# A change to a kernel

A Trainium2 kernel in raw Bass. Each change is traced through the code before it is run; then its result is given, and at the end why.

## The inputs

From the reference program:

~~~python
D_MODEL = 1024
BATCH = 1
SEQ = 512
DEPTH = 2
CTX_LEN = 256
GRID_W = 64
HEAD_DIM = 64
Q_BLOCK = 128
ROPE_BASE = 10000.0
EPS = 1e-6
NEG_INF = -1e30
WIN = 128
A_HEADS = 8
A_KV_HEADS = 2
A_GROUP = A_HEADS // A_KV_HEADS
B_HEADS = 4
B_NOPE = 64
B_ROPE = 32
B_V = 64
B_Q_RANK = 256
B_KV_RANK = 128
C_HEADS = 4
C_DH = 32
C_V = 2 * C_DH
A_WIDTH = A_HEADS * HEAD_DIM
B_WIDTH = B_HEADS * B_V
C_WIDTH = C_HEADS * C_V
MIX_WIDTH = A_WIDTH + B_WIDTH + C_WIDTH
IN_SPLITS = (A_HEADS * HEAD_DIM, A_KV_HEADS * HEAD_DIM, A_KV_HEADS * HEAD_DIM,
             B_Q_RANK, B_KV_RANK, B_ROPE,
             C_HEADS * 2 * C_DH, C_HEADS * 2 * C_DH, C_HEADS * C_V)
IN_WIDTH = sum(IN_SPLITS)
N_EXPERTS = 16
EC_FACTOR = 2
D_EXPERT = 512
kernel_name = "hybrid_parallel_heads_diffusion_block"
_drawn_inputs = setup_inputs
def setup_inputs(seed: int = 0) -> dict:
    key = jax.random.key(seed)
    ks = jax.random.split(key, 25)
    def nrm(k, shape, s):
        return jax.random.normal(k, shape, jnp.float32) * s
    def gain(k, shape):
        return 1.0 + nrm(k, shape, 0.02)
    return {
        "x": nrm(ks[0], (BATCH, SEQ, D_MODEL), 1.0),
        "c": nrm(ks[1], (BATCH, D_MODEL), 1.0),
        "ctx": nrm(ks[2], (BATCH, CTX_LEN, D_MODEL), 1.0),
        "c_ctx": nrm(ks[3], (D_MODEL,), 1.0),
        "norm1": gain(ks[4], (DEPTH, D_MODEL)),
        "norm2": gain(ks[5], (DEPTH, D_MODEL)),
        "w_ada": nrm(ks[6], (DEPTH, D_MODEL, 6 * D_MODEL), 0.5 * D_MODEL ** -0.5),
        "b_ada": nrm(ks[7], (DEPTH, 6 * D_MODEL), 0.02),
        "w_in": nrm(ks[8], (DEPTH, D_MODEL, IN_WIDTH), D_MODEL ** -0.5),
        "sink": nrm(ks[9], (DEPTH, A_HEADS), 0.5),
        "mla_q_norm": gain(ks[10], (DEPTH, B_Q_RANK)),
        "w_uq": nrm(ks[11], (DEPTH, B_Q_RANK, B_HEADS * (B_NOPE + B_ROPE)), B_Q_RANK ** -0.5),
        "mla_kv_norm": gain(ks[12], (DEPTH, B_KV_RANK)),
        "w_ukv": nrm(ks[13], (DEPTH, B_KV_RANK, B_HEADS * (B_NOPE + B_V)), B_KV_RANK ** -0.5),
        "lam_q1": nrm(ks[14], (DEPTH, C_DH), 0.1),
        "lam_k1": nrm(ks[15], (DEPTH, C_DH), 0.1),
        "lam_q2": nrm(ks[16], (DEPTH, C_DH), 0.1),
        "lam_k2": nrm(ks[17], (DEPTH, C_DH), 0.1),
        "diff_norm": gain(ks[18], (DEPTH, C_V)),
        "w_out": nrm(ks[19], (DEPTH, MIX_WIDTH, D_MODEL), MIX_WIDTH ** -0.5),
        "w_router": nrm(ks[20], (DEPTH, D_MODEL, N_EXPERTS), D_MODEL ** -0.5),
        "w_gate": nrm(ks[21], (DEPTH, N_EXPERTS, D_MODEL, D_EXPERT), D_MODEL ** -0.5),
        "w_up": nrm(ks[22], (DEPTH, N_EXPERTS, D_MODEL, D_EXPERT), D_MODEL ** -0.5),
        "w_down": nrm(ks[23], (DEPTH, N_EXPERTS, D_EXPERT, D_MODEL), D_EXPERT ** -0.5),
        "final_norm": gain(ks[24], (D_MODEL,)),
    }
def setup_inputs(seed=0):
    import zlib
    import numpy as np
    out = dict(_drawn_inputs(seed))
    spreads = {}
    factors = {'norm1': 8.0,
     'norm2': 6.01,
     'sink': 8.0,
     'mla_q_norm': 8.0,
     'mla_kv_norm': 8.0,
     'lam_q1': 8.0,
     'lam_k1': 7.033,
     'lam_q2': 5.636,
     'lam_k2': 3.757,
     'diff_norm': 8.0,
     'final_norm': 2.85}
    for name, (base, spread) in spreads.items():
        noise = np.random.default_rng([zlib.crc32(name.encode()), seed]).standard_normal(out[name].shape)
        drawn = base * np.exp(spread * noise) if base else spread * noise
        out[name] = jnp.asarray(drawn.astype(out[name].dtype))
    for name, factor in factors.items():
        out[name] = (out[name] * factor).astype(out[name].dtype)
    return out
~~~

## The kernel

This version passes the check below. Parts that the changes do not touch are left out, as marked.

~~~python
from contextlib import ExitStack
import numpy as np
import concourse.bass as bass
from concourse import mybir
F32 = mybir.dt.float32
U32 = mybir.dt.uint32
ALU = mybir.AluOpType
ACT = mybir.ActivationFunctionType
AX_X = mybir.AxisListType.X
P = 128
D = 1024
KT = D // P
SEQ, CTX = 512, 256
TOK = SEQ + CTX
LT, CT = SEQ // P, CTX // P
NT = LT + CT
# ... lines 17 to 29 left out
NE, FE = 16, 512
CAP_L, CAP_C = 2 * SEQ // NE, 2 * CTX // NE
# ... lines 32 to 47 left out
def shape_constants():
# ... lines 49 to 56 left out
    for c0, s0, rot in ((K_CA, K_SA, HD), (K_CB, K_SB, B_ROPE)):
        nf = rot // 4
        inv = (np.float32(ROPE_BASE) ** (-np.arange(nf, dtype=np.float32) / np.float32(nf))).astype(np.float32)
        for t in range(LT):
            tok = t * P + np.arange(P)
            for axis, pos in enumerate((tok // GRID_W, tok % GRID_W)):
# ... lines 63 to 65 left out
                k[:, c0 + o:c0 + o + 2 * nf] = np.concatenate([cos, cos], 1)
# ... lines 67 to 70 left out
def nq(l):
    return NT if l < DEPTH - 1 else LT
# ... lines 73 to 82 left out
class Steps:
    def __init__(self, eng, sem):
        self.eng, self.sem, self.base, self.n = eng, sem, 0, 0
    def did(self, ins):
        ins.then_inc(self.sem, 1)
        self.n += 1
        self.eng.wait_ge(self.sem, self.base + self.n)
def key_tiles(l, qi, kind):
    if qi >= LT:
        lat = []
    elif kind == "A":
        lat = list(range(max(0, qi - 1), min(LT - 1, qi + 1) + 1))
    else:
        lat = list(range(LT))
    c0 = SEQ - P * len(lat)
    return [(t, c0 + P * n) for n, t in enumerate(lat)] + [(LT + c, SEQ + P * c) for c in range(CT)]
def act_share(n):
    return min(4, n - 1)
def keys_only(l, t):
    return l == DEPTH - 1 and t >= LT
# ... lines 103 to 109 left out
MAIN = [(l, t, ch) for l in range(DEPTH) for t in range(NT) for ch in range(NCH)]
SMALL = [(l, t, u) for l in range(DEPTH) for t in range(NT) for u in small_uses(l, t)]
# ... lines 112 to 117 left out
def tile_before(l, t, k=1):
    n = l * NT + t - k
    return n // NT, n % NT
# ... lines 121 to 134 left out
def build(nc, x, c, ctx_in, c_ctx, norm1, norm2, w_ada, b_ada, w_in, sink, q_norm, w_uq, kv_norm, w_ukv,
# ... lines 136 to 142 left out
    x_s = nc.dram_tensor("x_s", (TOK, D), F32).ap()
    h2_s = nc.dram_tensor("h2_s", (TOK, D), F32).ap()
# ... lines 145 to 147 left out
    store = sb("store", NBLK * TOK + TOK + 2 * 2 * TOK)
# ... lines 149 to 180 left out
    qk_t = store[:, 0:NBLK * TOK].rearrange("p (b t) -> p b t", b=NBLK)
    o = NBLK * TOK
    va = store[:, o:o + TOK].rearrange("p (t n) -> p t n", t=NT)
    vb = store[:, o + TOK:o + 3 * TOK].rearrange("p (t n) -> p t n", t=NT)
    vc = store[:, o + 3 * TOK:o + 5 * TOK].rearrange("p (t n) -> p t n", t=NT)
# ... lines 186 to 199 left out
    pw = TOK + 8
    prob = [work[:, n * pw:(n + 1) * pw] for n in range(3)]
    o = 3 * pw
    prob_t = [work[:, o + n * TOK:o + (n + 1) * TOK].rearrange("p (b t) -> p b t", b=NT) for n in range(4)]
    o += 4 * TOK
# ... lines 205 to 211 left out
    rtop = work[:, 3 * D + 64:3 * D + 64 + TOK]
    sval = work[:, 4 * D:4 * D + P]
    sidx_f = work[:, 4 * D + P:4 * D + 2 * P]
    sidx = work[:, 4 * D + 2 * P:4 * D + 3 * P].bitcast(U32)
    tmpo = work[:, 5 * D:5 * D + 512]
    fgain = work[:, 0:D]
    fx = [work[:, (1 + t) * D:(2 + t) * D] for t in range(LT)]
# ... lines 219 to 236 left out
    fgain_in, fx_in = sem("fgain_in"), [sem(f"fx_in{t}") for t in range(LT)]
# ... lines 238 to 245 left out
    sumsq, ms_done, rstd_done, xhat, t1_mm, h_done = (
        sem("sumsq"), sem("ms_done"), sem("rstd_done"), sem("xhat"), sem("t1_mm"), sem("h_done"))
# ... lines 248 to 256 left out
    wo_mm, xo_done, lg_mm, rmax_done, rexp_done, aff_done, at_mm, at_ev = (
        sem("wo_mm"), sem("xo_done"), sem("lg_mm"), sem("rmax_done"), sem("rexp_done"), sem("aff_done"),
        sem("at_mm"), sem("at_ev"))
# ... lines 260 to 271 left out
    def tile_no(l, t):
        return l * NT + t
    def step_no(l, qi, j):
        return (l * NT + qi) * NS + j
    def item_no(l, qi, i):
        return (l * NT + qi) * NI + i
# ... lines 278 to 288 left out
    ATT = [(l, qi) for l in range(DEPTH) for qi in range(nq(l))]
# ... lines 290 to 306 left out
    with nc.Block() as block:
        @block.sync
        def _(sp):
# ... lines 310 to 318 left out
            def freed(item):
# ... lines 320 to 322 left out
                elif kind == "in":
                    sp.wait_ge(main_mm, main_count(l, NT - 1, n))
                elif kind == "out":
                    sp.wait_ge(wo_mm, 2 * tile_no(l, nq(l) - 1) + n + 1)
# ... lines 327 to 381 left out
            for n, (kind, half_, dst, landed, _, _) in enumerate(PAIR_SLOTS):
                if kind == "u":
                    sp.wait_ge(pv_mm, pair_no(DEPTH - 1, LT - 1, NI - 1) + 1)
# ... lines 385 to 398 left out
            for t in range(LT):
                sp.dma_start(fx[t], x_s[t * P:(t + 1) * P, :]).then_inc(fx_in[t], 16)
            for t in range(LT):
                sp.wait_ge(out_done, t + 1)
                sp.dma_start(out[0, t * P:(t + 1) * P, :], fx[t]).then_inc(out_stored, 16)
            sp.wait_ge(out_stored, 16 * LT)
        @block.gpsimd
        def _(pool):
# ... lines 407 to 449 left out
            def tile_rows(l, t):
                if l:
                    return x_s[t * P:(t + 1) * P, :]
                return x[0, t * P:(t + 1) * P, :] if t < LT else ctx_in[0, (t - LT) * P:(t - LT + 1) * P, :]
            norms = 0
            for l in range(DEPTH):
# ... lines 456 to 460 left out
                else:
                    pool.wait_ge(o_ev, pair_no(0, NT - 1, NI - 1) + 1)
                    projection_weights(l)
                    modulation_columns(l, 0)
                for t in range(NT + 1):
                    if t < NT:
                        if l and t == 0:
                            pool.wait_ge(scattered, 16 * NE)
                        if norms + t >= 2:
                            pool.wait_ge(xhat, norms + t - 1)
                            load_x(l, t)
                        if norms + t:
                            norm_power(norms + t)
                    if t >= 1:
                        n = tile_no(l, t - 1)
# ... lines 476 to 478 left out
                norms += NT
                pool.wait_ge(zeroed, 3)
                pool.wait_ge(small_ev, small_count(l, NT - 1))
                def pad_queries(qi):
# ... lines 483 to 487 left out
                    cols = slice(qi * P, (qi + 1) * P)
                    for k in range(2):
                        own.did(pool.tensor_copy(z[64 * k:64 * k + 64, 4 * k:4 * k + 4, :],
                                                 qk_t[64 * k:64 * k + 64, B_AQ:B_AQ + 4, cols]))
                    for r in range(4):
                        last = pool.tensor_copy(z[32 * r:32 * r + 32, 8 + r:16:4, :],
                                                qk_t[32 * r:32 * r + 32, B_CQ:B_CQ + 2, cols])
                        if r < 3:
                            own.did(last)
                    last.then_inc(qz_done, 1)
                pad_queries(0)
                for qi in range(nq(l)):
                    g = ATT.index((l, qi))
                    if qi + 1 < nq(l):
# ... lines 502 to 516 left out
                for t in range(nq(l) + 1):
                    g = tile_no(l, t)
                    if t < nq(l):
                        pool.wait_ge(xhat, norms + max(0, t - 1))
# ... lines 521 to 523 left out
                    if t >= 1:
                        g = tile_no(l, t - 1)
# ... lines 526 to 528 left out
                        norm_power(norms + t - 1)
                        pool.wait_ge(xhat, norms + t)
                        pool.dma_start(h2_s[(t - 1) * P:t * P, :], hx[:]).then_inc(h2_stored, 16)
                norms += nq(l)
                pool.wait_ge(wo_mm, 2 * tile_no(l, nq(l) - 1) + 2)
                pool.dma_start(g2[0:CAP_L, :], mod_s[l, 0, 5 * D:6 * D].partition_broadcast(CAP_L)).then_inc(g2_in, 16)
                more, i = (CAP_C, 1) if nq(l) > LT else (CAP_L, 0)
                pool.dma_start(g2[CAP_L:CAP_L + more, :],
                               mod_s[l, i, 5 * D:6 * D].partition_broadcast(more)).then_inc(g2_in, 16)
                pool.wait_ge(h2_stored, 16 * (tile_no(l, nq(l) - 1) + 1))
                pool.wait_ge(xs_stored, 16 * (tile_no(l, nq(l) - 1) + 1))
                pool.wait_ge(gi_done, l + 1)
                rows = CAP_L + (CAP_C if nq(l) > LT else 0)
# ... lines 542 to 577 left out
            def gather(p):
                ic = ix[:, 2 * p:2 * p + 1]
                pool.tensor_copy(ic, gidx[:, p:p + 1])
                own.did(pool.tensor_copy(ix[0:CAP_L, 2 * p + 1:2 * p + 2], gidx[0:CAP_L, PAIRS + p:PAIRS + p + 1]))
# ... lines 582 to 585 left out
            def scatter(p):
                for h in range(2):
                    pool.wait_ge(y_done, PAIR_BASE + p + 1)
                    pool.wait_ge(scattered, 16 * (PAIR_BASE + 2 * p + h))
                    pool.indirect_dma_start(
                        out=x_s[:, :],
                        out_offset=bass.IndirectOffsetOnAxis(ap=ix[0:CAP_L, 2 * p + h:2 * p + h + 1], axis=0),
                        in_=y[p % 2][CAP_L * h:CAP_L * (h + 1), :], in_offset=None, compute_op=ALU.add
# ... lines 594 to 600 left out
            for t in range(LT):
# ... lines 602 to 604 left out
        def _(act):
# ... lines 606 to 617 left out
            norms = 0
            for l in range(DEPTH):
                def square(t):
                    wait_x(act, tile_no(l, t))
                    if norms + t >= 2:
                        act.wait_ge(ms_done, norms + t - 1)
                    if norms + t >= 1:
                        act.wait_ge(xhat, norms + t)
                        act.wait_ge(t1_mm, norms + t)
                    if l and t == 0:
                        act.wait_ge(h2_stored, 16 * tile_no(0, NT))
                    act.activation(hx[:], xt[:, (t % 2) * D:(t % 2 + 1) * D], ACT.Square,
                                   accum_out=ss[:, (norms + t) % 2:(norms + t) % 2 + 1]).then_inc(sumsq, 1)
                def main_evacuate(t, ch):
                    n = tile_no(l, t)
# ... lines 633 to 659 left out
                def squares2(t):
                    n = tile_no(l, t)
# ... lines 662 to 670 left out
                def small_evacuate(t, u):
                    if u not in small_uses(l, t):
                        return
                    n = tile_no(l, t)
                    act.wait_ge(small_mm, small_count(l, t, u))
                    src = ps[:, 6 + u % 2, :]
                    cols = slice(t * P, (t + 1) * P)
# ... lines 678 to 703 left out
                for t in range(NT + 1):
                    if t + 1 < NT:
                        square(t + 1)
                    for ch in range(NCH):
                        if t < NT:
# ... lines 709 to 718 left out
                        if t < NT and ch == 3:
                            squares2(t)
                norms += NT
                def softmax(s):
# ... lines 723 to 726 left out
                    c0, c1 = kt[0][1], TOK + (kind == "A")
# ... lines 728 to 732 left out
                    act.activation(prob[n % 3][:, c0:c1], bank(2 * (n % 2), 2)[:, c0:c1], ACT.Exp,
                                   bias=negm[:, j:j + 1], scale=scale,
                                   accum_out=sums[:, j:j + 1]).then_inc(exp_done, 1)
                seq = [(l, qi, j) for qi in range(nq(l)) for j in range(NS)]
# ... lines 737 to 750 left out
                    if n >= 2:
                        act.wait_ge(back_mm, n - 1)
                    act.copy(ov[n % 2], ps[:, 6, 0:P]).then_inc(ov_ev, 1)
                softmax(seq[0])
                softmax(seq[1])
                for k, s in enumerate(seq):
                    _, qi, j = s
                    kind = STEPS[j][0]
                    if k + 2 < len(seq) and kind == "C":
                        softmax(seq[k + 2])
                    if LASTSTEP[j]:
                        i = item_no(l, qi, ITEM[j])
                        nb = act_share(len(key_tiles(l, qi, kind)))
                        act.wait_ge(t_mm, i + 1)
                        if i >= 4:
                            act.wait_ge(pv_mm, i // 2 - 1)
                        act.copy(prob_t[i % 4][:, 0:nb, :],
                                 bank(4)[:, 0:nb * P].rearrange("p (b t) -> p b t", b=nb)).then_inc(pta_ev, 1)
                    if k + 2 < len(seq) and kind != "C":
                        softmax(seq[k + 2])
                    if LASTSTEP[j] and ITEM[j] % 2 == 0:
                        values_evacuate(pair_behind(l, qi, ITEM[j], 1))
                    if qi and LASTSTEP[j] and ITEM[j] == OT_AFTER:
                        output_half(qi - 1)
                    n = ada_sum_at(l, qi, j)
                    if n is not None:
                        ada_evacuate(n)
                values_evacuate((nq(l) - 1, NI - 2))
                output_half(nq(l) - 1)
                def square_o(t):
                    n = norms + t
                    act.wait_ge(xo_done, tile_no(l, t) + 1)
                    act.wait_ge(ms_done, n - 1)
                    act.wait_ge(t1_mm, n)
                    if t:
                        act.wait_ge(h2_stored, 16 * tile_no(l, t))
                    act.activation(hx[:], xt[:, (t % 2) * D:(t % 2 + 1) * D], ACT.Square,
                                   accum_out=ss[:, n % 2:n % 2 + 1]).then_inc(sumsq, 1)
                def router_exp(t):
                    act.wait_ge(rmax_done, tile_no(l, t) + 1)
                    act.activation(aff_e, ps[:, 6, 0:NE], ACT.Exp, bias=rmx, accum_out=rsum).then_inc(rexp_done, 1)
                def affinity_store(t):
# ... lines 793 to 802 stand in the diff
                if l:
                    act.wait_ge(y_done, NE)
                if l == DEPTH - 1:
                    act.copy(gval[0:CAP_L, 0:PAIRS], ps[0:CAP_L, 6, 0:NE:2])
                    act.copy(gval[CAP_L:P, 0:PAIRS], ps[CAP_L:P, 6, 1:NE:2]).then_inc(gv_done, 1)
                    break
                act.copy(gval[0:rows, :], ps[0:rows, 6, 0:NE]).then_inc(gv_done, 1)
                def step(n, b, first):
                    if b < NE:
                        act.wait_ge(gate_mm, n + 1)
                        if not (l == 0 and first and b == 0):
                            act.wait_ge(hid_done, n)
                        act.activation(sg[0:rows, :], ps[0:rows, 2, :], ACT.Silu).then_inc(silu_done, 1)
                    if not first or b >= 1:
                        act.wait_ge(hidt_mm, n)
                        if not (l == 0 and first and b < 3):
                            act.wait_ge(down_mm, n - 2)
                        act.copy(hid_t[(b - 1) % 2][:, :, 0:rows],
                                 ps[:, 4, 0:4 * rows].rearrange("p (k t) -> p k t", k=4)).then_inc(hidt_ev, 1)
                for e in range(LOOP_E):
                    step(l * NE + e, e, True)
                with act.Fori(0, (NE - LOOP_E) // BODY) as it:
                    for b in range(BODY):
                        step(BODY * it + (l * NE + LOOP_E + b), LOOP_E + b, False)
                step(l * NE + NE, NE, False)
            with act.Fori(0, PAIRS // 2) as it:
                for b in range(2):
                    n = 2 * it + (PAIR_BASE + b)
                    act.wait_ge(gate_mm, n + 1)
                    act.wait_ge(hid_done, n)
                    act.activation(sg, ps[:, 2, :], ACT.Silu).then_inc(silu_done, 1)
                    act.wait_ge(hidt_mm, n + 1)
                    act.wait_ge(down_mm, n - 1)
                    act.copy(hid_t[b], ps[:, 4, :].rearrange("p (k t) -> p k t", k=4)).then_inc(hidt_ev, 1)
            act.wait_ge(xgt_ev, PAIR_BASE + PAIRS)
            for t in range(LT):
                act.wait_ge(fx_in[t], 16)
                if t:
                    act.wait_ge(fss_done, t)
                act.activation(bank(0, 2), fx[t], ACT.Square, accum_out=fss[:, t:t + 1]).then_inc(fss_done, 1)
        @block.vector
        def _(dve):
            own = Steps(dve, dve_did)
            dve.wait_ge(csil_e, 1)
            own.did(dve.tensor_scalar(ctmp[:, 16:32], ctmp[:, 16:32], 1.0, None, ALU.add))
            own.did(dve.reciprocal(ctmp[:, 32:48], ctmp[:, 16:32]))
# ... lines 849 to 857 left out
            def lambda_products(l):
# ... lines 859 to 861 left out
                own.did(dve.tensor_tensor(q[:, 0:4:2, :], q[:, 0:4:2, :], q[:, 1:4:2, :], ALU.mult))
                dve.tensor_reduce(s[:, 0:2], q[:, 0:4:2, :], AX_X, ALU.add).then_inc(lam_p, 1)
                dve.wait_ge(lam_e, l + 1)
                own.did(dve.tensor_tensor(s[:, 4:5], s[:, 3:4], s[:, 2:3], ALU.subtract))
                own.did(dve.tensor_scalar(s[:, 5:6], s[:, 4:5], -lam_init(l), None, ALU.add))
                own.did(dve.tensor_scalar(dgain[:], dgain[:], 1.0 - lam_init(l), None, ALU.mult))
            neg_lam = lamb[:, 4 * C_DH + 5:4 * C_DH + 6]
            mc = modc[:].rearrange("p (v i k) -> p v i k", v=4, i=2)
            def first_columns(n):
                dve.wait_ge(ada_sum, n + 1)
                rows, v = slice(64 * (n % 2), 64 * (n % 2) + 64), n // 2
# ... lines 873 to 894 left out
            def modulate(dst, src, part, i, width):
                a = mc[:, 2 * part + 1, i, :].unsqueeze(2).to_broadcast([P, KT, width])
                b = mc[:, 2 * part, i, :].unsqueeze(2).to_broadcast([P, KT, width])
                own.did(dve.tensor_tensor(dst, src, a, ALU.mult))
                return dve.tensor_tensor(dst, dst, b, ALU.add)
            def rope(v, units, nf, cos, sin):
# ... lines 901 to 905 left out
                for r in range(2):
                    own.did(dve.tensor_tensor(tm[:, :, :, r, :], v4[:, :, :, 1 - r, :],
                                              s4[:, :, r, :].unsqueeze(1).to_broadcast([P, units, 2, nf]), ALU.mult))
                own.did(dve.tensor_tensor(vv, vv, cos.unsqueeze(1).to_broadcast([P, units, w]), ALU.mult))
                return dve.tensor_tensor(v, v, rtmp[:, 0:units * w], ALU.add)
            norms = 0
            for l in range(DEPTH):
                def prepare(t):
                    n = norms + t
                    mean_square(n)
                    if n >= 1:
                        dve.wait_ge(t1_mm, n)
                    if l and t == 0:
                        dve.wait_ge(h2_stored, 16 * tile_no(0, NT))
                    normalise(n, t % 2, hx[:]).then_inc(xhat, 1)
                def modulated(t):
                    n = tile_no(l, t)
                    dve.wait_ge(t1_mm, norms + t + 1)
# ... lines 924 to 927 left out
                    modulate(h_t[n % 2], bank(4, 2).rearrange("p (k t) -> p k t", k=KT), 0, int(t >= LT),
                             P).then_inc(h_done, 1)
                def finish_b(t):
                    n = tile_no(l, t)
                    p = pt[n % 2]
                    dve.wait_ge(small_ev, small_count(l, t, 2))
                    if t < LT:
# ... lines 935 to 939 left out
                        for r in range(2):
                            own.did(dve.tensor_tensor(
                                tm[:, :, :, r, :], q5[:, :, :, 1 - r, :],
                                sin[:, :, r, :].unsqueeze(1).to_broadcast([P, B_HEADS, 2, 8]), ALU.mult))
                        own.did(dve.tensor_tensor(qr, qr, cos.unsqueeze(1).to_broadcast([P, B_HEADS, 32]), ALU.mult))
                        own.did(dve.tensor_tensor(
# ... lines 946 to 948 left out
                def finish_main(t):
                    n = tile_no(l, t)
# ... lines 951 to 962 left out
                    if t < LT:
                        own.did(rope(p[:, QA:VA], A_HEADS + A_KV, 16, kc[:, K_CA + t * 64:K_CA + t * 64 + 64],
                                     kc[:, K_SA + t * 64:K_SA + t * 64 + 64]))
                    dve.wait_ge(main_ev, main_count(l, t, 3))
                    if t < LT:
# ... lines 968 to 990 left out
                for t in range(NT + 1):
                    if t + 1 < NT:
# ... lines 993 to 995 left out
                    if t + 1 < NT:
                        modulated(t + 1)
                    if t < NT:
                        finish_main(t)
                norms += NT
                def row_max(s):
# ... lines 1002 to 1005 left out
                    c0, c1 = kt[0][1], TOK + (kind == "A")
# ... lines 1007 to 1009 left out
                    if kind == "A" and qi < LT:
                        if 0 < qi < LT - 1:
                            v = sc[:, 0:512].rearrange("p (b t) -> p b t", b=4)[:, 1:4:2, :]
                            mk = kc[:, K_MASK:K_MASK + 2 * P].rearrange("p (b t) -> p b t", b=2)
                        elif qi:
                            v, mk = sc[:, c0:c0 + P], kc[:, K_MASK:K_MASK + P]
                        else:
                            v, mk = sc[:, SEQ - P:SEQ], kc[:, K_MASK + P:K_MASK + 2 * P]
                        own.did(dve.tensor_tensor(v, v, mk, ALU.add))
                    own.did(dve.tensor_reduce(mx[:, n % 2:n % 2 + 1], sc[:, c0:c1], AX_X, ALU.max))
                    dve.tensor_scalar(negm[:, j:j + 1], mx[:, n % 2:n % 2 + 1], -scale, None, ALU.mult
                                      ).then_inc(neg_done, 1)
                seq = [(l, qi, j) for qi in range(nq(l)) for j in range(NS)]
                def finish_pair(pair):
# ... lines 1024 to 1030 left out
                    own.did(dve.reciprocal(rinv[:, i:i + 2], src))
# ... lines 1032 to 1040 left out
                def norm_c(qi):
# ... lines 1042 to 1045 left out
                    own.did(dve.tensor_tensor(cq3, oc, oc, ALU.mult))
                    own.did(dve.tensor_reduce(css, cq3, AX_X, ALU.add))
                    dve.tensor_scalar(cms, css, 1.0 / C_V, EPS, ALU.mult, ALU.add).then_inc(cms_done, 1)
                    own.did(dve.tensor_tensor(oc, oc, dgain[:].unsqueeze(1).to_broadcast([P, C_HEADS, C_V]),
# ... lines 1050 to 1053 left out
                def output_half(qi):
                    g = ATT.index((l, qi))
                    dve.wait_ge(ot_mm, g + 1)
                    for b in range(4, 8):
                        last = dve.tensor_copy(qk_t[:, OT_BLOCK[b], qi * P:(qi + 1) * P],
                                               bank(5)[:, (b - 4) * P:(b - 3) * P])
                    last.then_inc(otd_ev, 1)
                row_max(seq[0])
                row_max(seq[1])
                for k, s in enumerate(seq):
                    _, qi, j = s
                    n = step_no(l, qi, j)
                    kind, h, m = STEPS[j]
                    it = item_no(l, qi, ITEM[j])
                    if kind == "C" and m == 0:
                        dve.wait_ge(exp_done, n + 2)
                        own.did(dve.reciprocal(r1[:, h:h + 1], sums[:, j + 1:j + 2]))
                        own.did(dve.scalar_tensor_tensor(out=cc[:, h:h + 1], in0=sums[:, j:j + 1], scalar=r1[:, h:h + 1],
                                                         in1=neg_lam, op0=ALU.mult, op1=ALU.mult))
                        c0 = key_tiles(l, qi, kind)[0][1]
                        dve.scalar_tensor_tensor(out=prob[n % 3][:, c0:TOK], in0=prob[(n + 1) % 3][:, c0:TOK],
                                                 scalar=cc[:, h:h + 1], in1=prob[n % 3][:, c0:TOK],
                                                 op0=ALU.mult, op1=ALU.add).then_inc(comb, 1)
                    if k + 2 < len(seq):
                        row_max(seq[k + 2])
                    if LASTSTEP[j]:
                        nb = len(key_tiles(l, qi, kind))
                        a = act_share(nb)
                        dve.wait_ge(t_mm, it + 1)
                        if it >= 4:
                            dve.wait_ge(pv_mm, it // 2 - 1)
                        dve.tensor_copy(prob_t[it % 4][:, a:nb, :],
                                        bank(5)[:, 0:(nb - a) * P].rearrange("p (b t) -> p b t", b=nb - a)
                                        ).then_inc(ptd_ev, 1)
                        if ITEM[j] % 2:
                            finish_pair(pair_behind(l, qi, ITEM[j], 1))
                        if qi and ITEM[j] == OT_AFTER:
                            output_half(qi - 1)
                    a = ada_at(l, qi, j)
                    if a is not None:
                        ada_copy(a)
                finish_pair((nq(l) - 1, NI - 2))
# ... lines 1096 to 1102 stand in the diff
                    x2 = xt[:, (t % 2) * D:(t % 2 + 1) * D]
                    for h in range(2):
                        dve.wait_ge(wo_mm, 2 * g + h + 1)
                        own.did(dve.tensor_tensor(tmpo, ps[:, 2 * (g % 2) + h, :],
                                                  g1[:, int(t >= LT), h * 512:(h + 1) * 512], ALU.mult))
                        last = dve.tensor_tensor(x2[:, h * 512:(h + 1) * 512], x2[:, h * 512:(h + 1) * 512], tmpo,
                                                 ALU.add)
                        if h == 0:
                            own.did(last)
                        else:
                            last.then_inc(xo_done, 1)
# ... lines 1114 to 1124 stand in the diff
                    dve.wait_ge(rexp_done, g + 1)
                    own.did(dve.reciprocal(rrec, rsum))
# ... lines 1127 to 1142 stand in the diff
                    last = dve.tensor_scalar(sidx_f[0:NE, CAP_L:rows], sidx_f[0:NE, CAP_L:rows], float(SEQ), None,
                                             ALU.add)
                if l == DEPTH - 1:
                    dve.tensor_copy(sval[0:NE, CAP_L:P], sval[0:NE, 0:CAP_L])
                    last = dve.tensor_copy(sidx_f[0:NE, CAP_L:P], sidx[0:NE, 0:CAP_L])
                last.then_inc(top_done, 1)
                dve.wait_ge(gt_mm, l + 1)
                if l:
                    dve.wait_ge(scattered, 16 * NE)
                dve.wait_ge(gv_done, l + 1)
                if l == DEPTH - 1:
                    dve.tensor_copy(gidx[0:CAP_L, 0:PAIRS], ps[0:CAP_L, 6, NE:2 * NE:2])
                    dve.tensor_copy(gidx[0:CAP_L, PAIRS:NE], ps[0:CAP_L, 6, NE + 1:2 * NE:2])
                    dve.tensor_copy(gidx[CAP_L:P, 0:PAIRS], ps[CAP_L:P, 6, NE + 1:2 * NE:2]).then_inc(gi_done, 1)
                    dve.wait_ge(g2_in, 32 * (l + 1))
                    break
                dve.tensor_copy(gidx[0:rows, :], ps[0:rows, 6, NE:2 * NE]).then_inc(gi_done, 1)
                dve.wait_ge(g2_in, 32 * (l + 1))
                def step(n, e, b, first):
                    if b < NE:
                        dve.wait_ge(xgt_mm, n + 1)
                        if not (l == 0 and first and b < 2):
                            dve.wait_ge(up_mm, n - 1)
                        for i, (r0, r1_) in enumerate([(0, CAP_L), (CAP_L, rows)][:1 + (rows > CAP_L)]):
                            src = ps[:, 0:2, 0:4 * rows].rearrange("p b (k t) -> p b k t", k=4)[:, :, :, r0:r1_]
                            dst = xg_t[b % 2].rearrange("p (b k) t -> p b k t", b=2)[:, :, :, r0:r1_]
                            w = r1_ - r0
                            for bb in range(2):
                                a_ = mc[:, 3, i, 4 * bb:4 * bb + 4].unsqueeze(2).to_broadcast([P, 4, w])
                                own.did(dve.tensor_tensor(dst[:, bb], src[:, bb], a_, ALU.mult))
                            d = xg_t[b % 2][:, :, r0:r1_]
                            last = dve.tensor_tensor(d, d, mc[:, 2, i, :].unsqueeze(2).to_broadcast([P, KT, w]),
                                                     ALU.add)
                            if i == 0 and rows > CAP_L:
                                own.did(last)
                        last.then_inc(xgt_ev, 1)
                    if not first or b >= 2:
                        dve.wait_ge(down_mm, n - 1)
                        if not (l == 0 and first and b < 4):
                            dve.wait_ge(scattered, (n - 3) * 16)
                        gv = gval[0:rows, bass.ds(e - 2, 1)] if not isinstance(e, int) else gval[0:rows, e - 2:e - 1]
                        dve.scalar_tensor_tensor(out=y[b % 2][0:rows, :], in0=bank(5, 2)[0:rows, :], scalar=gv,
# ... lines 1185 to 1194 left out
                per = (3 if rows > CAP_L else 0) + 2
# ... lines 1196 to 1206 left out
            with dve.Fori(0, PAIRS // 2) as it:
                own.base = 4 * it
                for b in range(2):
# ... lines 1210 to 1212 left out
                    for bb in range(2):
                        a_ = mc[:, 3, 0, 4 * bb:4 * bb + 4].unsqueeze(2).to_broadcast([P, 4, P])
                        own.did(dve.tensor_tensor(xg_t[b][:, 4 * bb:4 * bb + 4, :],
# ... lines 1216 to 1233 left out
            for t in range(LT):
                if t + 1 < LT:
# ... lines 1236 to 1240 left out
        def _(pe):
# ... lines 1242 to 1255 left out
            def ada_columns(n):
# ... lines 1257 to 1259 left out
                rows = slice(64 * (n % 2), 64 * (n % 2) + 64)
# ... lines 1261 to 1270 left out
            norms = 0
            for l in range(DEPTH):
                def transpose_x(t):
                    n = norms + t
                    pe.wait_ge(xhat, n + 1)
                    if n:
                        pe.wait_ge(h_done, n)
                    for k in range(KT):
                        last = pe.transpose(bank(4, 2)[:, k * P:(k + 1) * P], hx[:, k:D:KT], ident)
                    last.then_inc(t1_mm, 1)
                def main(t, ch):
                    n = tile_no(l, t)
                    w = weights(("in", l, ch), IN_CHUNK[ch][1] - IN_CHUNK[ch][0])
                    a, b = chunk_cols(l, t, ch)
                    if ch == 0:
                        pe.wait_ge(h_done, norms + t + 1)
# ... lines 1287 to 1300 left out
                def small(t, u):
                    n = tile_no(l, t)
# ... lines 1303 to 1352 left out
                for t in range(NT + 1):
                    for ch in range(NCH):
                        if t < NT:
# ... lines 1356 to 1359 left out
                        if ch == 1 and t + 1 < NT:
                            transpose_x(t + 1)
                norms += NT
                def scores(s):
# ... lines 1364 to 1372 left out
                    cols = slice(qi * P, (qi + 1) * P)
# ... lines 1374 to 1382 left out
                    lat = [t for t in kt if t < LT]
                    if lat:
                        w = len(lat) * P
                        pe.matmul(dst[:, SEQ - w:SEQ], lhs, qk_t[0:rows, kb, lat[0] * P:lat[0] * P + w],
                                  start=True, stop=True)
                    last = pe.matmul(dst[:, SEQ:TOK], lhs, qk_t[0:rows, kb, SEQ:TOK], start=True, stop=True)
                    if kind == "A":
# ... lines 1390 to 1392 left out
                        last = pe.matmul(dst[:, TOK:TOK + 1], ident, sinkb[:, c:c + 1], start=True, stop=True)
                    last.then_inc(s_mm, 1)
                seq = [(l, qi, j) for qi in range(nq(l)) for j in range(NS)]
                pe.wait_ge(main_ev, main_count(l, NT - 1, 3))
                pe.wait_ge(sq2, tile_no(l, NT - 1) + 1)
                pe.wait_ge(small_ev, small_count(l, NT - 1))
                scores(seq[0])
                scores(seq[1])
                def transpose_prob(s):
# ... lines 1402 to 1405 left out
                    if kind == "C":
                        pe.wait_ge(comb, C_HEADS * (l * NT + qi) + h + 1)
# ... lines 1408 to 1416 left out
                    for b, (_, c0) in enumerate(kt):
                        last = pe.transpose(ps[:, 4 + (b >= a), (b - a * (b >= a)) * P:][:, 0:P],
                                            src[:, c0:c0 + P], ident)
# ... lines 1420 to 1435 left out
                                v = va[:, t, (h // 4) * HD:(h // 4 + 1) * HD]
                            else:
                                v = (vb if kind == "B" else vc)[:, t, h * 64:(h + 1) * 64]
                            last = pe.matmul(ps[64 * n:64 * n + 64, 6, 0:P], v, prob_t[(it + n) % 4][:, b, :],
                                             start=(b == 0), stop=(b == len(kt) - 1))
                    last.then_inc(pv_mm, 1)
                def back(pair):
                    if pair is None:
                        return
                    n = pair_no(l, *pair)
                    pe.wait_ge(ov_ev, n + 1)
                    pe.transpose(ps[:, 6, P:2 * P], ov[n % 2], ident).then_inc(back_mm, 1)
                def output_transposes(qi):
                    g = ATT.index((l, qi))
                    pe.wait_ge(on_done, g + 1)
                    it = item_no(l, qi, OT_AFTER) + NI if qi < nq(l) - 1 else item_no(l, qi, NI - 1)
                    pe.wait_ge(pta_ev, it + 1)
                    pe.wait_ge(ptd_ev, it + 1)
                    for kk in range(KT):
                        last = pe.transpose(bank(4, 2)[:, kk * P:(kk + 1) * P], ob[g % 2][:, kk:D:KT], ident)
                    last.then_inc(ot_mm, 1)
                for k, s in enumerate(seq):
                    _, qi, j = s
                    if k + 2 < len(seq):
                        scores(seq[k + 2])
                    if LASTSTEP[j]:
                        if qi and ITEM[j] == OT_AFTER + 1:
                            g = ATT.index((l, qi))
                            pe.wait_ge(ota_ev, g)
                            pe.wait_ge(otd_ev, g)
                        transpose_prob(s)
                        (back if ITEM[j] % 2 else values)(pair_behind(l, qi, ITEM[j], 1))
                        if qi and ITEM[j] == OT_AFTER:
                            output_transposes(qi - 1)
                    a = ada_at(l, qi, j)
                    if a is not None:
                        ada_product(a)
                    a = ada_sum_at(l, qi, j)
                    if a is not None:
                        ada_total(a)
                values((nq(l) - 1, NI - 2))
                back((nq(l) - 1, NI - 2))
# ... lines 1478 to 1488 stand in the diff
                    last.then_inc(lg_mm, 1)
                def affinities(t):
                    g = tile_no(l, t)
                    pe.wait_ge(aff_done, g + 1)
                    if t:
                        pe.wait_ge(at_ev, g)
                    pe.transpose(ps[0:NE, 7, 0:P], aff, ident).then_inc(at_mm, 1)
                ng = len([a for a in ATT if a[0] <= l])
                pe.wait_ge(ota_ev, ng)
                pe.wait_ge(otd_ev, ng)
# ... lines 1499 to 1505 stand in the diff
                            if t >= 2:
                                pe.wait_ge(xo_done, g - 1)
                            if t == 0:
                                wait_slot(pe, ("out", l, h))
                            w = weights(("out", l, h))
                            for k in range(KT):
# ... lines 1512 to 1519 stand in the diff
                if l == DEPTH - 1:
                    pe.transpose(ps[:, 6, 0:NE], sval[0:NE, 0:P], ident[0:NE, 0:NE])
                    pe.transpose(ps[:, 6, NE:2 * NE], sidx_f[0:NE, 0:P], ident[0:NE, 0:NE]).then_inc(gt_mm, 1)
                    break
                pe.transpose(ps[0:rows, 6, 0:NE], sval[0:NE, 0:rows], ident[0:NE, 0:NE])
                pe.transpose(ps[0:rows, 6, NE:2 * NE], sidx_f[0:NE, 0:rows], ident[0:NE, 0:NE]).then_inc(gt_mm, 1)
                def step(n, b, r, first, pair):
                    def landed(q, pos):
                        pe.wait_ge(ring_in[q % NSLOT], pos)
                    if b < NE:
                        before = [] if l == 0 and first and b == 0 else [(xgt_ev, n)]
                        wait_in_loop(pe, counts, gt_mm, l + 1, (xg_in[b % 2], pair * 16 + 16), *before)
                        for k in range(KT):
                            last = pe.transpose(ps[:, k // 4, (k % 4) * rows:(k % 4 + 1) * rows],
                                                xg[b % 2][0:rows, k:D:KT], ident[0:rows, 0:rows])
                        last.then_inc(xgt_mm, 1)
                    if not first or b >= 2:
                        pe.wait_ge(hidt_ev, n - 1)
                        if not (l == 0 and first and b == 2):
                            pe.wait_ge(y_done, n - 2)
                        landed(*r[0])
                        w = slot(r[0][0]).rearrange("p (k n) -> p k n", k=4)
                        for h in range(2):
                            for k in range(4):
                                last = pe.matmul(ps[0:rows, 5 + h, :], hid_t[b % 2][:, k, 0:rows],
                                                 w[:, k, h * 512:(h + 1) * 512], start=(k == 0), stop=(k == 3))
                        last.then_inc(down_mm, 1)
                    if b < NE:
                        pe.wait_ge(xgt_ev, n + 1)
                        if not (l == 0 and first and b == 0):
                            pe.wait_ge(silu_done, n)
                        landed(*r[1])
                        w = slot(r[1][0]).rearrange("p (k n) -> p k n", k=KT)
                        for k in range(KT):
                            last = pe.matmul(ps[0:rows, 2, :], xg_t[b % 2][:, k, 0:rows], w[:, k, :],
                                             start=(k == 0), stop=(k == KT - 1))
                        last.then_inc(gate_mm, 1)
                    if not first or b >= 1:
                        if b <= NE:
                            before = [] if l == 0 and first and b == 1 else [(hidt_ev, n - 1)]
                            wait_in_loop(pe, counts, gt_mm, l + 1, (hid_done, n), *before)
                            for k in range(4):
# ... lines 1562 to 1589 left out
            halves = [slice(CAP_L * h, CAP_L * (h + 1)) for h in range(2)]
            with pe.Fori(0, PAIRS // 2) as it:
                for b in range(2):
# ... lines 1593 to 1604 left out
                    for g, (bk, read, done) in enumerate(((2, silu_done, gate_mm), (3, hid_done, up_mm))):
# ... lines 1606 to 1612 left out
                        last.then_inc(done, 1)
# ... lines 1614 to 1621 left out
                    for c0 in range(2):
                        for k in range(4):
                            for h in range(2):
                                last = pe.matmul(ps[halves[h], 5 + c0, :], hid_t[b][:, k, halves[h]],
                                                 pair_w[4 + h][0][:, k, c0 * 512:(c0 + 1) * 512],
# ... lines 1627 to 1632 left out
def kernel(**inputs):
# ... lines 1634 to 1640 left out
    args.append(nc.dram_tensor("out_0_dram", (1, SEQ, D), F32, kind="ExternalOutput").ap())
# ... lines 1642 to 1644 left out
~~~

## The check

Each version is built for the chip and then run in the instruction-level simulator with its race detector on. The run must end, and the outputs must be finite and agree with the reference within bounds. A version can fail by a data race, a semaphore race, a deadlock, NaN or inf, wrong values, a read of memory that it has not written, or a refusal by the build. The simulator fills memory that was never written with NaN and refuses most reads of bytes that still belong to an earlier tile.

## Change 1, to the kernel above

~~~diff
--- before.py
+++ after.py
@@ -793,10 +793,13 @@
                     g = tile_no(l, t)
                     act.wait_ge(at_mm, g + 1)
                     act.copy(rtop[0:NE, t * P:(t + 1) * P], ps[0:NE, 7, 0:P]).then_inc(at_ev, 1)
-                for t in range(nq(l)):
-                    square_o(t)
-                    router_exp(t)
-                    affinity_store(t)
+                for t in range(nq(l) + 2):
+                    if t >= 2:
+                        affinity_store(t - 2)
+                    if t < nq(l):
+                        square_o(t)
+                    if 1 <= t <= nq(l):
+                        router_exp(t - 1)
                 norms += nq(l)
                 rows = CAP_L + (CAP_C if nq(l) > LT else 0)
                 act.wait_ge(gt_mm, l + 1)
@@ -1096,7 +1099,7 @@
                 output_half(nq(l) - 1)
                 modulation(l, 1)
                 dve.wait_ge(g1_in, 16 * 3 * (l + 1))
-                for t in range(nq(l)):
+                def residual(t):
                     g = tile_no(l, t)
                     n = norms + t
                     dve.wait_ge(xo_in[t % 2], 16 * (g // 2 + 1))
@@ -1114,11 +1117,15 @@
                             dve.wait_ge(xo_done, g + 1)
                     mean_square(n)
                     normalise(n, t % 2, hx[:]).then_inc(xhat, 1)
-                    dve.wait_ge(t1_mm, n + 1)
+                def modulated_rows(t):
+                    g = tile_no(l, t)
+                    dve.wait_ge(t1_mm, norms + t + 1)
                     if t:
                         dve.wait_ge(lg_mm, g)
                     modulate(h2_t, bank(4, 2).rearrange("p (k t) -> p k t", k=KT), 1, int(t >= LT),
                              P).then_inc(h_done, 1)
+                def router_softmax(t):
+                    g = tile_no(l, t)
                     dve.wait_ge(lg_mm, g + 1)
                     own.did(dve.tensor_reduce(rmx, ps[:, 6, 0:NE], AX_X, ALU.max))
                     dve.tensor_scalar(rmx, rmx, -1.0, None, ALU.mult).then_inc(rmax_done, 1)
@@ -1127,16 +1134,33 @@
                     if t:
                         dve.wait_ge(at_mm, g)
                     dve.tensor_scalar(aff, aff_e, rrec, None, ALU.mult).then_inc(aff_done, 1)
+                rows = CAP_L + (CAP_C if nq(l) > LT else 0)
+                sets = [(0, SEQ, 0, CAP_L)] + ([(SEQ, TOK, CAP_L, CAP_C)] if nq(l) > LT else [])
+                rounds = [(a, b, c0 + 8 * r, r == cap // 8 - 1) for a, b, c0, cap in sets for r in range(cap // 8)]
+                early = 3 if nq(l) > LT else 0
+                def top_round(a, b, c0, done):
+                    o8 = slice(c0, c0 + 8)
+                    own.did(dve.max(sval[0:NE, o8], rtop[0:NE, a:b]))
+                    own.did(dve.max_index(sidx[0:NE, o8], sval[0:NE, o8], rtop[0:NE, a:b]))
+                    if not done:
+                        own.did(dve.match_replace(rtop[0:NE, a:b], sval[0:NE, o8], rtop[0:NE, a:b], -1.0))
+                for t in range(nq(l)):
+                    if early and t == NT - 1:
+                        dve.wait_ge(at_ev, tile_no(l, LT - 1) + 1)
+                        for r in rounds[:early]:
+                            top_round(*r)
+                    residual(t)
+                    if t:
+                        router_softmax(t - 1)
+                    modulated_rows(t)
+                router_softmax(nq(l) - 1)
                 norms += nq(l)
-                rows = CAP_L + (CAP_C if nq(l) > LT else 0)
-                dve.wait_ge(at_ev, tile_no(l, nq(l) - 1) + 1)
-                sets = [(0, SEQ, 0, CAP_L)] + ([(SEQ, TOK, CAP_L, CAP_C)] if nq(l) > LT else [])
-                for a, b, c0, cap in sets:
-                    for r in range(cap // 8):
-                        o8 = slice(c0 + 8 * r, c0 + 8 * r + 8)
-                        own.did(dve.max(sval[0:NE, o8], rtop[0:NE, a:b]))
-                        own.did(dve.max_index(sidx[0:NE, o8], sval[0:NE, o8], rtop[0:NE, a:b]))
-                        own.did(dve.match_replace(rtop[0:NE, a:b], sval[0:NE, o8], rtop[0:NE, a:b], -1.0))
+                if not early:
+                    dve.wait_ge(at_ev, tile_no(l, LT - 1) + 1)
+                for r in rounds[early:]:
+                    if r[0] == SEQ:
+                        dve.wait_ge(at_ev, tile_no(l, nq(l) - 1) + 1)
+                    top_round(*r)
                 last = dve.tensor_copy(sidx_f[0:NE, 0:CAP_L], sidx[0:NE, 0:CAP_L])
                 if nq(l) > LT:
                     own.did(dve.tensor_copy(sidx_f[0:NE, CAP_L:rows], sidx[0:NE, CAP_L:rows]))
@@ -1478,11 +1502,11 @@
                 output_transposes(nq(l) - 1)
                 def logits(t):
                     g = tile_no(l, t)
-                    n = norms + t
-                    transpose_x(t)
-                    pe.wait_ge(h_done, n + 1)
+                    pe.wait_ge(h_done, norms + t + 1)
                     if t == 0:
                         pe.wait_ge(g1_in, 16 * 3 * (l + 1))
+                    if t:
+                        pe.wait_ge(rexp_done, g)
                     for k in range(KT):
                         last = pe.matmul(ps[:, 6, 0:NE], h2_t[:, k, :], wr[:, k * NE:(k + 1) * NE],
                                          start=(k == 0), stop=(k == KT - 1))
@@ -1499,7 +1523,7 @@
                 pe.wait_ge(o_ev, pair_no(l, nq(l) - 1, NI - 1) + 1)
                 if l == 0:
                     pe.wait_ge(ada_out, len(ada_items) - ADA_FIRST)
-                for t in range(nq(l) + 1):
+                for t in range(nq(l) + 2):
                     g = tile_no(l, t)
                     for h in range(2):
                         if t < nq(l):
@@ -1512,8 +1536,10 @@
                                 last = pe.matmul(ps[:, 2 * (g % 2) + h, :], qk_t[:, OT_BLOCK[k], t * P:(t + 1) * P],
                                                  w[:, k, :], start=(k == 0), stop=(k == KT - 1))
                             last.then_inc(wo_mm, 1)
-                        if t >= 1:
-                            (logits if h == 0 else affinities)(t - 1)
+                        if h == 0 and t >= 2:
+                            affinities(t - 2)
+                        if 1 <= t <= nq(l):
+                            (logits if h else transpose_x)(t - 1)
                 norms += nq(l)
                 rows = CAP_L + (CAP_C if nq(l) > LT else 0)
                 pe.wait_ge(top_done, l + 1)
~~~

### Trace

1. The diff, in order.
 - ACT: one loop over `t` becomes a skewed loop of `nq(l) + 2` trips: `affinity_store(t - 2)`, `square_o(t)`, `router_exp(t - 1)`. Touches hx, ss, aff_e, rsum, rtop, banks 6 and 7.
 - DVE: the tile body is cut into `residual`, `modulated_rows`, `router_softmax`. Touches tmpo, xt, hx, h2_t, rmx, rrec, aff, banks 0 to 6.
 - DVE: top-k becomes `top_round`; three rounds run before `residual(5)` in layer 0, and the last `match_replace` of each set is dropped. Touches rtop, sval, sidx.
 - PE: `logits` loses `transpose_x` and gains `pe.wait_ge(rexp_done, g)`.
 - PE: trips become `nq(l) + 2`. Order in trip t: wo(t,0), affinities(t-2), transpose_x(t-1), wo(t,1), logits(t-1).

2. First trips, layer 0 (norms = 6, g = t).
 - PE trip 0 issues wo(0,0) and wo(0,1).
 - DVE `residual(0)` waits wo_mm 1 and 2, then raises xo_done to 1. ACT `square_o(0)` waits on that, and `mean_square`/`normalise` raise xhat to 7. DVE `modulated_rows(0)` waits t1_mm 7.
 - PE trip 1: wo(1,0), then `transpose_x(0)` (xhat 7, h_done 6) gives t1_mm 7, then wo(1,1), then `logits(0)` waits h_done 7, which `modulated_rows(0)` gives.
 - Nothing here waits on a later item.

3. Trip 1 on the other engines.
 - ACT `square_o(1)` waits xo_done 2, t1_mm 7 and h2_stored 16. The store comes from Pool after xhat 7. Then `router_exp(0)` waits rmax_done 1.
 - DVE finishes `residual(1)` first, then `router_softmax(0)` waits lg_mm 1 and gives rmax_done 1. It waits rexp_done 1, and gives aff_done 1.
 - `residual(1)` needs `square_o(1)`, which sits before `router_exp(0)` on ACT. No cycle.

4. Middle trip t = 3.
 - PE wo(3,0) waits xo_done g-1 = 2, from `residual(1)`. `affinities(1)` waits aff_done 2, given by `router_softmax(1)` in DVE trip 2, and at_ev 1, given by `affinity_store(0)` in ACT trip 2. `transpose_x(2)` waits xhat 9 and h_done 8, both from DVE trips 2 and 1. wo(3,1) follows. `logits(2)` waits h_done 9 and rexp_done 2 (`router_exp(1)`, ACT trip 2).
 - ACT: `affinity_store(1)` waits at_mm 2 from PE trip 3; `square_o(3)` waits t1_mm 9, from the same PE trip.
 - DVE `residual(3)` waits wo_mm 8, PE trip 3, then sumsq. `router_softmax(2)` waits lg_mm 3. `modulated_rows(3)` waits t1_mm 10, PE trip 4, where `affinities(2)` needs aff_done 3, already given one call earlier on DVE. The chain moves forward.

5. Last trips, nq = 6.
 - PE trip 6: `affinities(4)`, `transpose_x(5)`, `logits(5)`. Trip 7: `affinities(5)`; the guard `1 <= t <= nq(l)` excludes the others.
 - ACT trip 6: store 4, exp 5. Trip 7: store 5.
 - DVE: the final `router_softmax(5)` stands after the loop.
 - Each of the three pieces runs six times, so later counts (at_ev 6, lg_mm 6) hold. Layer 1 starts with g = 6 and four tiles; `tile_no(1, 3) + 1` = 10 = 6 + 4.

6. Does bank 6 collide? `logits(t)` writes `ps[:, 6, 0:NE]`; the readers for t-1 are DVE's reduce and ACT's Exp. The new `rexp_done, g` wait covers Exp, and Exp waited for rmax_done, which follows the reduce completed under `own.did`. For t = 0 the bank's attention uses still lie behind the `o_ev` wait. Bank 7: `affinities(t)` waits at_ev g, so the copy of the previous tile is out.

7. Banks 4 and 5 with the split transpose: `transpose_x(t)` has `if n: pe.wait_ge(h_done, n)`, so `modulated_rows(t-1)` has read them. Banks 0 to 3: wo(t) at `2 * (g % 2) + h` waits xo_done for tile t-2. Every accumulation group finishes before the next call, so no start flag clears an open group.

8. Can aff_e be overwritten too soon? `router_exp(t)` writes it while the `aff` multiply of t-1 carries no `own.did`. The Exp waits rmax_done of t. DVE reached that after lg_mm of t, and PE issued `logits(t)` after `affinities(t-1)`, which waited for aff_done of t-1. Ordered through completion semaphores. rsum was read under `own.did`.

9. aff itself: rewritten after `at_mm, g`. rmx: rewritten for t only after DVE waited rexp_done of t-1. h2_t: `modulated_rows(t)` waits lg_mm g. tmpo: the h=1 read is closed by `dve.wait_ge(xo_done, g + 1)` at the end of that branch.

10. hx has readers PE `transpose_x(t-1)` and the Pool DMA to h2_s. `square_o(t)` still waits `t1_mm, n` and `h2_stored`, and `normalise(t)` follows its sumsq. The delay of the transpose by position leaves both guards intact.

11. Early rounds: at t = 5 DVE waits at_ev 4. `affinity_store(3)` is in ACT trip 5, ahead of `square_o(5)`, and needs at_mm 4. PE trip 5 gives that after wo(5,0), whose wait is xo_done 4 (`residual(3)`); aff_done 4 came in DVE trip 4. No cycle with `residual(5)`.

12. Bytes of the early rounds: rtop columns 0:512 are touched; `affinity_store(4)` writes 512:640, disjoint. rtop spans 3136 to 3904, sval 4096 to 4224, sidx 4352 to 4480, tmpo 5120 to 5632: disjoint. The prob_t views cover rtop, sval and sidx (2328 to 5400), but DVE has by then waited wo_mm and at_ev, both later than PE's value matmuls. Lines 205 to 211, with other work views, are left out.

13. Round list: latent 64/8 = 8 rounds, context 32/8 = 4. `rounds[:3]` plus `rounds[3:]` covers all 12 once. Context rounds wait at_ev 6. In layer 1, early = 0 and 8 rounds follow the wait for 10. The dropped `match_replace` came after the last index of its set and no printed line reads rtop later; `max_index` is under `own.did` before `sidx_f` copies. Operands are those used before. `own.n` shifts consistently, as `did` adds its own wait.

14. Names: `rows` is set earlier and still used; `modulated_rows` and `router_softmax` define their g; `n` left `logits` and its printed lines do not use it. `norms` is advanced only after the last call. The g2 loads wait for the last wo_mm as before; the router tail running after that point uses the same buffers as the last tile's did.

15. Weighing: no fault was found. The riskiest new access is `logits(t)` into bank 6 and the Exp into aff_e with the router one tile behind; `pe.wait_ge(rexp_done, g)` closes the first and PE's `affinities` before `logits` the second. The version is expected to pass, the remaining doubt being the views and Pool lines left out.

Verdict before the run: it passes the check (chance of passing: 91 in 100).

### Result

The version passed the check.

## Why change 1 passed

A near version deadlocked:

~~~text
DeadlockException: Deadlock detected!
simulate(): machine quiescent with 14 timeline(s) still parked — deadlock:
  Core 0: DVE waits for ACT, ACT waits for DVE.
  The program has branches, so an instruction said to be still to come may never run.
  Core 0: DVE is stuck at I-4934 (Max, kernel.py:1143): at_ev (Sem191) is 3 and must be >= 4. ACT I-2258 (TensorCopy, kernel.py:795) would add 1, but comes 3 instructions after I-2254, where ACT is stuck; 6 more instructions would add to it.
  Core 0: ACT is stuck at I-2254 (EventSemaphore, just before kernel.py:787): xo_done (Sem185) is 5 and m
~~~

From that version to this one:

~~~diff
--- before.py
+++ after.py
@@ -795,8 +795,8 @@
                     act.copy(rtop[0:NE, t * P:(t + 1) * P], ps[0:NE, 7, 0:P]).then_inc(at_ev, 1)
                 for t in range(nq(l) + 2):
+                    if t >= 2:
+                        affinity_store(t - 2)
                     if t < nq(l):
                         square_o(t)
-                    if t >= 2:
-                        affinity_store(t - 2)
                     if 1 <= t <= nq(l):
                         router_exp(t - 1)
~~~

The riskiest spot is the new early wait. In layer 0, before `residual(5)`, DVE runs `dve.wait_ge(at_ev, tile_no(l, LT - 1) + 1)`, so it needs at_ev 4. The fourth increment comes from `affinity_store(3)`, which ACT reaches in trip 5. In the same trip `square_o(5)` waits for xo_done 6, which only `residual(5)` raises.

This version keeps `if t >= 2: affinity_store(t - 2)` ahead of `square_o(t)`. The store needs at_mm 4. PE gives that in its trip 5 after the first half of output product 5 (xo_done 4) and `affinities(3)`, which needs aff_done 4 and at_ev 3. All of these are reached before DVE's wait, so the chain ends.

The near version placed `square_o(t)` first. Its message shows both ends of the cycle: DVE at `Max` with at_ev 3 and needing 4, and ACT parked with xo_done at 5, ahead of the TensorCopy that would add 1. The required xo_done value is cut off in the message; the code gives 6.

The rule comes from the code and the message: each engine takes its instructions in program order, so an increment behind a blocked wait never comes. The Trainium skill's PSUM page also calls the ScalarE and VectorE queues strict FIFO.

The trace in hindsight. The forecast was right. Step 11 decided it: it put `affinity_store(3)` "in ACT trip 5, ahead of `square_o(5)`" and followed at_mm 4 back through xo_done 4 and aff_done 4. The near version's message confirms that this order is what matters, though step 15 ranked bank 6 and aff_e as riskier.

Step 12 left other work views unseen, and step 14 relied on left-out lines for the g2 buffers. The pass settles those doubts for the checker only; a run on the chip is not run.

To carry over. When a consumer's wait is moved ahead of work in a software-pipelined loop, find the producer of the last needed increment and check that, on its own in-order engine, it precedes any wait on that delayed work, in the very trip where the early wait falls.
